# Two-block sequence model with convolution, attention and product-key expert retrieval

A Trainium2 kernel in Tile, and a series of changes to it. Each change is traced through the code, then its result is given.

Weights are streamed from HBM into `raw` tiles, and `split` turns each half into a rounded high part and a low remainder in F32R, so that `mm3` and `mm3s` form near-fp32 products from three matmuls. The slots for these parts come from pools that the list in `ring` names in turn, and the products use eight PSUM banks, `acc0` to `acc3` and `bank0` to `bank3`. The first block mixes tokens and applies an MLP; the second runs attention and pooling, projects through `wout2`, and prepares `hs` and `h` for the product-key search. The expert stage computes 128 blocks of `expert_in` into `wt0` and `wt1`, scatters the gates in, and sums the `v` products into `y` before the last norm. Tile orders everything by the accesses to each tile and by slot release, with `tc.keep_in_program_order` and `tc.issue_after` adding order at chosen places.

## The inputs

The reference program's inputs, by name, type and shape:

~~~text
x: float32 [1, 256, 1024]
norm_mix_pre: float32 [1024]
norm_mix_post: float32 [1024]
norm_mlp_pre: float32 [1024]
norm_mlp_post: float32 [1024]
w_in: float32 [1024, 3600]
b_gates: float32 [16]
conv_w: float32 [3, 2560]
conv_b: float32 [2560]
mlstm_norm_w: float32 [512]
hyena_norm_w: float32 [512]
filt_w1: float32 [33, 64]
filt_b1: float32 [64]
filt_w2: float32 [64, 64]
filt_b2: float32 [64]
filt_w3: float32 [64, 64]
filt_b3: float32 [64]
filt_w4: float32 [64, 2048]
filt_freq: float32 [3, 64]
filt_bias: float32 [2, 512]
w_out: float32 [1024, 1024]
w_mlp_in: float32 [1024, 4096]
w_mlp_out: float32 [4096, 1024]
c_2: float32 [1, 1024]
w_ada_2: float32 [1, 1024, 6144]
b_ada_2: float32 [1, 6144]
norm1_g_2: float32 [1, 1024]
w_in_2: float32 [1, 1024, 2048]
pool_w_2: float32 [1, 4, 128, 128]
pool_scale_2: float32 [1, 512]
w_out_2: float32 [1, 1024, 1024]
norm2_g_2: float32 [1, 1024]
peer_wq_2: float32 [1, 1024, 2048]
peer_subkeys_2: float32 [1, 2, 128, 128]
peer_u_2: float32 [1, 16384, 1024]
peer_v_2: float32 [1, 16384, 1024]
final_g_2: float32 [1024]
~~~

## The kernel

This version passes the check below. Parts that the changes do not touch are left out, as marked.

~~~python
import math
from contextlib import ExitStack
import numpy as np
import concourse.bass as bass
import concourse.tile as tile
from concourse import mybir
F32 = mybir.dt.float32
F32R = mybir.dt.float32r
I32 = mybir.dt.int32
U32 = mybir.dt.uint32
BF = mybir.dt.bfloat16
F16 = mybir.dt.float16
AF = mybir.ActivationFunctionType
OP = mybir.AluOpType
AX = mybir.AxisListType
S = 256
D = 1024
EPS = 1e-6
MAGIC = 12582912.0
RSQRT = (0.6758666038513184, 520012000.0, 1.6168338060379028, 2.0819191932678223, 1.9504718780517578)
NEG = -1e30
GATE = 32768.0
NBLK = 128
LEAD = 40
SEARCH = 1.72
PACE = 2.8
WARM = 32
LAST = 3
SCRATCH = 48
_COLS = {}
def _cols_layout():
    if not _COLS:
        at = 0
        for name, n in (("mix_pre", 8), ("cw0", 20), ("cw1", 20), ("cw2", 20), ("cb", 20),
# ... lines 35 to 39 left out
CHUNKS = (("conv", 10), ("mv", 2), ("mo", 2), ("wout", 4), ("w1", 16), ("w2", 16),
          ("qkvu", 8), ("wout2", 4), ("wq", 8))
def kernel_body(tc, A, out):
    nc = tc.nc
    V, SC, G, PE = nc.vector, nc.scalar, nc.gpsimd, nc.tensor
    PS = bass.MemoryType.PSUM
# ... lines 46 to 50 left out
    with ExitStack() as top:
        res = top.enter_context(tc.tile_pool(name="res", bufs=1))
        actp = top.enter_context(tc.tile_pool(name="actp", bufs=1))
        tiny = top.enter_context(tc.tile_pool(name="tiny", bufs=2))
        xstack = ExitStack()
        xp = xstack.enter_context(tc.tile_pool(name="xp", bufs=1))
        pacc = top.enter_context(tc.tile_pool(name="pacc", bufs=1, space=PS))
        rings = [3, 0, 0, 0]
        def cycle(i, names):
            rings[i] += 1
            return pacc.tile([128, 512], F32, name=names[rings[i] % len(names)])
        def bank():
            return cycle(1, [f"bank{i}" for i in range(rings[0])])
        def hbank():
            return cycle(2, ("acc0", "acc1"))
        def mbank():
            return cycle(3, ("acc2", "acc3", "bank3"))
        turn = [0]
        def aux():
            turn[0] += 1
            return pacc.tile([128, 512], F32, name=f"acc{turn[0] % 4}")
        x = [xp.tile([128, D], F32, name=f"x{t}") for t in range(2)]
        cols = res.tile([128, colmap["all"][1]], F32, name="cols")
        cst = res.tile([128, 128], F32, name="cst")
# ... lines 75 to 79 left out
        def col(name, i):
            a, _ = colmap[name]
            return cols[:, a + i:a + i + 1]
        ident = cst
        zero = res.tile([128, 1], F32, name="zero")
        V.memset(zero, 0.0)
        ones = res.tile([128, 128], F32R, name="ones")
        V.memset(ones.bitcast(F32), 1.0)
        def rsqrt(dst, ss, n, scale):
            v = tiny.tile([128, 8], F32, name="rs_v")[:, :n]
            t = tiny.tile([128, 8], F32, name="rs_t")[:, :n]
            k, m, c1, c2, c3 = RSQRT
            V.tensor_scalar(v, ss, -k * scale if isinstance(scale, float) else scale, -k * EPS, op0=OP.mult, op1=OP.add)
            V.tensor_scalar(dst.bitcast(I32), v.bitcast(I32), -0.5, m, op0=OP.mult, op1=OP.add)
            if n == 1:
# ... lines 95 to 100 left out
            def square():
                V.tensor_mul(t, dst, dst)
                V.tensor_mul(t, t, v)
# ... lines 104 to 108 left out
        def sum_squares(src, scr):
            ss = tiny.tile([128, 3], F32, name="ss")
            if isinstance(src, (list, tuple)):
                for i in range(2):
                    SC.activation(scr[:, 512 * i:512 * i + 512], src[i], AF.Square, accum_out=ss[:, i:i + 1])
                V.tensor_add(ss[:, 2:3], ss[:, 0:1], ss[:, 1:2])
            else:
                SC.activation(scr, src, AF.Square, accum_out=ss[:, 2:3])
            return ss[:, 2:3]
        def row_rstd(src, scr):
            r = tiny.tile([128, 1], F32, name="rstd")
            rsqrt(r, sum_squares(src, scr), 1, 1.0 / D)
            return r
        def act_tile():
            act_tile.t = actp.tile([128, 8, 2, 256], F32R, name="act")
            return act_tile.t[:, :, 0, :], act_tile.t[:, :, 1, :]
# ... lines 125 to 137 left out
        def bcast(name, t):
            a = A[name]
            nc.sync.dma_start(t, bass.AP(tensor=a.tensor, offset=a.offset, ap=[[0, 128], [1, a.shape[-1]]]))
            return t
        streams = ExitStack()
        raw = streams.enter_context(tc.tile_pool(name="raw", bufs=3, side="right"))
        whl = streams.enter_context(tc.tile_pool(name="whl", bufs=4, side="right"))
        more = ExitStack()
        whl2 = more.enter_context(tc.tile_pool(name="whl2", bufs=2, side="right"))
        ring = [0, [whl] * 4 + [whl2] * 2]
        rawring = [0, [raw] * 3]
        def load(name, i, cuts=1):
            pool = rawring[1][rawring[0] % len(rawring[1])]
            rawring[0] += 1
            r = pool.tile([128, 2048], F32, name="raw")
            n = 2048 // cuts
            for c in range(0, 2048, n):
                nc.sync.dma_start(r[:, c:c + n], A["ws"][base[name] + i][:, c:c + n])
            return r
        def split(r, half, eng=V, keep=lambda ins: ins):
            pool = ring[1][ring[0] % len(ring[1])]
            ring[0] += 1
            h = pool.tile([128, 1024], F32R, name="whi")
            l = pool.tile([128, 1024], F32R, name="wlo")
            src = r[:, half * 1024:half * 1024 + 1024]
            keep(SC.copy(h, src))
            eng.tensor_sub(l, src, h.bitcast(F32))
            return h, l
        def halves_at(hs):
            def at(c, n):
                h, l = hs[c // 1024]
                c %= 1024
                return h[:, c:c + n], l[:, c:c + n]
            return at
        def chunk(r, eng=(V, V), keep=lambda ins: ins):
            return halves_at([split(r, 0, eng[0], keep), split(r, 1, eng[1], keep)])
        def switch(ring, more=(), less=None):
            at = ring[0] % len(ring[1])
            ring[:] = 0, [p for p in ring[1][at:] + ring[1][:at] if p is not less] + list(more)
        def order_slots(*pools):
            ring[:] = 0, list(pools)
        def mm3(o, lh, ll, rh, rl, start, stop):
            PE.matmul(o, ll, rh, start=start, stop=False)
            PE.matmul(o, lh, rl, start=False, stop=False)
            PE.matmul(o, lh, rh, start=False, stop=stop)
        def mm3s(outs, terms, start=True, stop=True):
            last = len(terms) - 1
            for part in range(3):
                for i, o in enumerate(outs):
                    for k, (lh, ll, *r) in enumerate(terms):
                        PE.matmul(o, ll if part == 1 else lh, r[i][part == 2], start=start and part == 0 and k == 0,
                                  stop=stop and part == 2 and k == last)
        def chan_pair(w, act, parts=1):
# ... lines 191 to 199 left out
        silc = res.tile([128, 8], F32, name="silc")
        units = [0]
        mods = {}
        def rada():
            if ada.pool is raw:
                if not rada.rest:
                    rawring[0] += 1
                    r = raw.tile([128, 2048], F32, name="raw")
                    rada.rest = [r[:, :D], r[:, D:]]
                return rada.rest.pop(0)
            return ada.pool.tile([128, D], F32, name=ada.name)
        def ada(n):
            for v, k, r in ada.loaded:
                if k == 0:
                    mods[v] = (xp if v == 0 else fin_p if v == 5 else pm).tile([128, D], F32, name=f"mod{v}")
                    tc.keep_in_program_order(SC.copy(mods[v], zero.to_broadcast([128, D])))
                    nc.sync.dma_start(mods[v][0:1, :], A["b_ada"][:, v * D:v * D + D])
                tc.keep_in_program_order(V.scalar_tensor_tensor(mods[v], r, silc[:, k:k + 1], mods[v], op0=OP.mult,
                                                                op1=OP.add))
            ada.loaded = []
            for _ in range(min(n, 48 - units[0])):
                r = rada()
                nc.sync.dma_start(r, A["ada"][units[0]])
                ada.loaded.append((*divmod(units[0], 8), r))
                units[0] += 1
        ada.loaded, ada.name, rada.rest = [], "rada", []
        def ada_sum(v, parts):
            m = mods[v]
            h, l = parts(m)
            for n in range(2):
                p = bank()
                for i, src in enumerate((l, h)):
                    PE.matmul(p, ones, src[:, n * 512:n * 512 + 512], start=i == 0, stop=i == 1)
                SC.copy(m[:, n * 512:n * 512 + 512], p)
            if v in (1, 4):
                V.scalar_tensor_tensor(m, m, 1.0, bcast("norm1" if v == 1 else "norm2", rada()), op0=OP.add,
                                       op1=OP.mult)
        with ExitStack() as b1:
            yp = b1.enter_context(tc.tile_pool(name="yp", bufs=1))
            pas = ExitStack()
            p1 = pas.enter_context(tc.tile_pool(name="p1", bufs=1))
            s1 = pas.enter_context(tc.tile_pool(name="s1", bufs=2))
            pa = pas.enter_context(tc.tile_pool(name="pa", bufs=1))
            filt = ExitStack()
            p0 = filt.enter_context(tc.tile_pool(name="p0", bufs=1, side="right"))
            onesb = p0.tile([128, 256], BF, name="nh")
            V.memset(onesb, 1.0)
            warm = pacc.tile([128, 512], F32, name="acc1")
            def keep_warm(n):
                for i in range(n):
                    tc.keep_in_program_order(PE.matmul(warm[:, :128], onesb[:, :128], onesb[:, :128], start=i == 0,
                                                       stop=i == n - 1))
# ... lines 252 to 255 left out
            def ahead(n):
                for _ in range(n - len(ready)):
                    if order:
                        which = order.pop(0)
                        ready.append((which, chunk(loaded[which] if which in loaded else load(*which))))
            chunk0 = load(*order[0], 2)
            wgate = raw.tile([128, 2048], F32, name="raw")
            rawring[0] += 1
            hyf = p0.tile([64, 256 + 64 * 3 + 2048], F32, name="hyf")
# ... lines 265 to 268 left out
            turned = [pacc.tile([128, 512], F32, name=n) for n in ("acc2", "acc3", "bank3", "acc0")]
            for t in range(2):
                scr = p0.tile([128, D], F32, name=("ev", "od")[t])
                ss = tiny.tile([128, 3], F32, name="ss")
# ... lines 273 to 276 left out
                r = tiny.tile([128, 1], F32, name="rstd")
# ... lines 278 to 295 left out
            g = p1.tile([128, 256], F32, name="g")
            gf, ab, bc, cm, av = (p1.tile([64, 256], F32, name=n) for n in ("gf", "ab", "bc", "cm", "av"))
            aT = p1.tile([128, 2, 36], F32, name="aT")
            enm = p1.tile([128, 2, 36], F32, name="enm")
            def gates():
# ... lines 301 to 313 left out
                nm = p1.tile([64, 256], F32, name="ab")
# ... lines 315 to 328 left out
            def take(*which):
                ahead(2)
                at, w = ready.pop(0)
                assert at == which
                return w
            def conv_chunk(j, parts=1):
                later = []
                w = take("conv", j)
                for u, p in enumerate(chan_pair(w, hn, parts)):
                    i = 2 * j + u
                    first = pa.tile([128, 256], F32, name=f"cv{i}") if i < 8 else s1.tile([128, 256], F32, name="cvh")
# ... lines 340 to 348 left out
                    r = s1.tile([128, 256], F32, name="cvr", bufs=4)
# ... lines 350 to 355 left out
                    if c == 0:
                        tok[grp] = p1.tile([128, 2, 512], F32, name=f"tok{grp % 2}")
# ... lines 358 to 383 left out
            masks, fdft, window = (p0.tile([128, n], F32, name=m)
                                   for n, m in ((256, "masks"), (512, "fdft"), (1024, "window")))
            dft = p1.tile([128, 1024], F32, name="dft")
# ... lines 387 to 390 left out
            h, l = (whl.tile([128, 1024], F32R, name=n) for n in ("whi", "wlo"))
# ... lines 392 to 399 left out
            identb = p1.tile([128, 128], BF, name="identb")
            G.tensor_copy(identb, ident)
            maskb = p1.tile([128, 256], BF, name="maskb")
# ... lines 403 to 405 left out
            def sine(i):
                p = hbank()[:64, :256]
                PE.matmul(p, hyf[:, 256 + 64 * i:320 + 64 * i], prev[0], start=True, stop=True)
                arg = p0.tile([64, 256], F32, name="arg")
                V.tensor_scalar(arg, p, col("fb", i)[:64], col("freq", i)[:64], op0=OP.add, op1=OP.mult)
                kk = p0.tile([128, 256], F32, name="kk")[:64]
# ... lines 412 to 416 left out
                nh = p0.tile([64, 256], F32, name="nh")
# ... lines 418 to 420 left out
            def filters(o):
                ev, od = (p0.tile([128, 2, 512], F32, name=n) for n in ("ev", "od"))
                for t in range(2):
# ... lines 424 to 427 left out
                    kf, kb = (p0.tile([128, 512], F32, name=n) for n in ("kf", "kb"))
# ... lines 429 to 435 left out
                for i, src in enumerate((ev, od)):
# ... lines 437 to 440 left out
                    e = p0.tile([128, 512], F32, name="ek")
                    SC.copy(e, pe)
                    s0, s1_ = spec[o, 0, i], spec[o, 1, i] = [p1.tile([128, 512], F32, name=f"sp{o}{k}{i}")
# ... lines 444 to 464 left out
            pb_ = hy.enter_context(tc.tile_pool(name="pb", bufs=2, side="right"))
            def fold(z):
                sd = pb_.tile([128, 2, 512], F32, name="sd")
                V.tensor_add(sd[:, 0], z[:, 0], z[:, 1])
                V.tensor_sub(sd[:, 1], z[:, 0], z[:, 1])
                return sd
            def hyena(o, z):
                sd = fold(z)
                ab_ = pb_.tile([128, 2, 2, 512], F32, name="ab", bufs=1)
                for k in range(2):
# ... lines 475 to 478 left out
                    for i, (ka, kb) in enumerate(((kc, ks), (ks, kc))):
                        t0, t1 = (pb_.tile([128, 512], F32, name=n) for n in ("t0", "t1"))
# ... lines 481 to 491 left out
                yA = pb_.tile([128, 512], F32, name="yA", bufs=1)
                SC.copy(yA, pA)
                zz = pb_.tile([128, 2, 512], F32, name="sd")
# ... lines 495 to 497 left out
            mv = [pa.tile([128, 4, 129], F32, name=f"mv{t}") for t in range(2)]
            mo = [pa.tile([128, 512], F32, name=f"mo{t}") for t in range(2)]
# ... lines 500 to 505 left out
            def mlstm_weights(h):
# ... lines 507 to 511 left out
                for d in range(2):
# ... lines 513 to 516 left out
                    w = pa.tile([128, 384], F32, name="w", bufs=4)
# ... lines 518 to 526 left out
            def mlstm_heads(h, ws):
                hs = slice(h * 128, h * 128 + 128)
                for d in range(2):
# ... lines 530 to 538 left out
                    den = s1.tile([128, 2], F32, name="den")
# ... lines 540 to 573 left out
            for t in range(2):
                V.tensor_mul(z[:, t], z[:, t], tok[2][:, t])
                sq = pb_.tile([128, 512], F32, name="t0")
                SC.activation(sq, z[:, t], AF.Square)
                ss = s1.tile([128, 8], F32, name="hss")
                V.tensor_reduce(ss, sq.rearrange("p (g c) -> p g c", g=8), axis=AX.X, op=OP.add)
                rs = s1.tile([128, 8], F32, name="hrs")
# ... lines 581 to 583 left out
            yt_ = yp.tile([128, 8, 2, 256], F32R, name="yt")
# ... lines 585 to 587 left out
            for t in range(2):
                hm = yy[t][:, :512]
                V.tensor_mul(hm, hm, mo[t])
                sq = pb_.tile([128, 512], F32, name="t0")
                ss = s1.tile([128, 4], F32, name="gss")
# ... lines 593 to 595 left out
                rs = s1.tile([128, 4], F32, name="grs")
# ... lines 597 to 603 left out
            pm = mid.enter_context(tc.tile_pool(name="pm", bufs=1, side="right"))
            xs = [pm.tile([128, D], F32, name=f"xs{t}") for t in range(2)]
            whl3 = mid.enter_context(tc.tile_pool(name="whl3", bufs=2, side="right"))
            pe = b1.enter_context(tc.tile_pool(name="pe", bufs=1, side="right"))
            whlx = b1.enter_context(tc.tile_pool(name="whlx", bufs=4, side="right"))
            order_slots(*[whl] * 4, *[whlx] * 4, *[whl2] * 2, *[whl3] * 2)
            halves = [slice(n * 512, n * 512 + 512) for n in range(2)]
            pre = bcast("norm_mlp_pre", pe.tile([128, D], F32, name="pre"))
            gain = bcast("norm_mix_post", pe.tile([128, D], F32, name="gain"))
            for t in range(2):
                nc.sync.dma_start(x[t], A["x"][t])
            def out_proj(name, act, order, late, eng=(V, V)):
                acc = [[pacc.tile([128, 512], F32, name=f"acc{2 * t + n}") for n in range(2)] for t in range(2)]
                ws = {}
                def part(c, t):
                    if c not in ws:
                        ws[c] = chunk(load(name, c), eng)
                    s = slice(t * 128, t * 128 + 128)
                    mm3s(acc[t], [(act[0][:, 2 * c + kk, s], act[1][:, 2 * c + kk, s],
                                   *(ws[c](kk * 1024 + n * 512, 512) for n in range(2))) for kk in range(2)],
                         c == order[0], c == order[-1])
# ... lines 625 to 632 left out
            def sum_halves(src, keep=lambda ins: ins):
                ss = tiny.tile([128, 3], F32, name="ss")
                for n in range(2):
                    junk = pm.tile([128, 512], F32, name="junk", bufs=2)
                    keep(SC.activation(junk, src[n], AF.Square, accum_out=ss[:, n:n + 1]))
                V.tensor_add(ss[:, 2:3], ss[:, 0:1], ss[:, 1:2])
                return ss[:, 2:3]
            def behind(instructions):
                stack = ExitStack()
                for ins in instructions:
                    stack.enter_context(tc.issue_after(ins.ins))
                return stack
            def turned_split(src, t, h, space=None):
                ts = slice(t * 128, t * 128 + 128)
                for n in range(2):
                    p = space[n] if space else bank()
                    for k in range(4):
                        PE.transpose(p[:, k * 128:k * 128 + 128], src[:, n * 512 + k * 128:n * 512 + k * 128 + 128],
                                     ident)
                    p = p.rearrange("p (k t) -> p k t", k=4)
                    last = (SC.copy(h[0][:, 4 * n:4 * n + 4, ts], p),
                            V.tensor_sub(h[1][:, 4 * n:4 * n + 4, ts], p, h[0][:, 4 * n:4 * n + 4, ts].bitcast(F32)))
                return last
            def residual_sums(t, acc, gain, lacks):
                ss = sum_halves(acc)
                for n, s in enumerate(halves):
                    V.scalar_tensor_tensor(xs[t][:, s], acc[n], lacks[0], gain[:, s], op0=OP.mult, op1=OP.mult)
                return ss
            def residual(t, acc, gain, lacks, ss=None):
                ss = residual_sums(t, acc, gain, lacks) if ss is None else ss
                r = tiny.tile([128, 1], F32, name="rstd")
                rsqrt(r, ss, 1, lacks[1])
                for s in halves:
                    V.scalar_tensor_tensor(x[t][:, s], xs[t][:, s], r, x[t][:, s], op0=OP.mult, op1=OP.add)
# ... lines 667 to 685 left out
            def mlp_sums(t):
                ss = sum_halves(acc[t])
                for n, s in enumerate(halves):
                    V.tensor_mul(xs[t][:, s], acc[t][n], gain[:, s])
                return ss
            def mlp_input(t, ss):
                r = tiny.tile([128, 1], F32, name="rstd")
                rsqrt(r, ss, 1, 1.0 / D)
                for s in halves:
                    V.scalar_tensor_tensor(x[t][:, s], xs[t][:, s], r, x[t][:, s], op0=OP.mult, op1=OP.add)
                    done = V.tensor_mul(xs[t][:, s], x[t][:, s], pre[:, s])
                return done
# ... lines 698 to 707 left out
        with ExitStack() as b2:
            p2 = b2.enter_context(tc.tile_pool(name="p2", bufs=1))
            s2 = b2.enter_context(tc.tile_pool(name="s2", bufs=2))
            most = ExitStack()
            raw2 = most.enter_context(tc.tile_pool(name="raw2", bufs=2))
            switch(rawring, [raw2] * 2)
            ada.pool = most.enter_context(tc.tile_pool(name="ra", bufs=3))
            hlp = most.enter_context(tc.tile_pool(name="hlp", bufs=1))
            def ada_parts(m):
                h, l = (hlp.tile([128, D], F32R, name=n) for n in ("h", "l"))
                SC.copy(h, m)
                V.tensor_sub(l, m, h.bitcast(F32))
                return h, l
            gain = bcast("norm_mlp_post", p2.tile([128, D], F32, name="gain"))
            lacks = []
            def first_rms():
                for t in range(2):
                    r, k = (p2.tile([128, 1], F32, name=f"{n}{t}") for n in ("la", "lk"))
                    rsqrt(r, sum_halves([x[t][:, s] for s in halves], tc.keep_in_program_order), 1, 1.0 / D)
                    V.tensor_mul(r, r, r)
                    V.scalar_tensor_tensor(k, r, -RSQRT[0] / D, r, op0=OP.mult, op1=OP.mult)
                    lacks.append((r, k))
            def relu2(pair):
                hs = []
                for u, p in enumerate(pair):
                    rl = s2.tile([128, 256], F32, name="relu")
                    SC.activation(rl, p, AF.Relu)
                    V.scalar_tensor_tensor(rl, p, 0.0, rl, op0=OP.max, op1=OP.mult)
                    hh = s2.tile([128, 256], F32R, name=f"hh{u}", bufs=4)
                    hl = s2.tile([128, 256], F32R, name=f"hl{u}", bufs=4)
# ... lines 738 to 741 left out
            hs = [relu2(p) for p in tok_pairs([chunk(load("w1", c)) for c in range(2)], hm,
                                               lambda n: s2.tile([128, n], F32, name="turned", bufs=4))]
            acc = [[pacc.tile([128, 512], F32, name=f"acc{2 * t + n}") for n in range(2)] for t in range(2)]
            order_slots(*[whl] * 4, *[whl2] * 2, *[whl3] * 2)
            def w2_part(c, w, kk, t):
                s = slice(t * 128, t * 128 + 128)
                for n in range(2):
                    mm3(acc[t][n], hs[c][kk][0][:, s], hs[c][kk][1][:, s], *w(kk * 1024 + n * 512, 512),
                        c == 0 and kk == 0, c == 15 and kk == 1)
            ws2 = {}
            for c in range(16):
                if c == 12:
                    order_slots(*[whl3] * 2, *[whl] * 2)
                if c == 13:
# ... lines 756 to 758 left out
                    whl4 = b2.enter_context(tc.tile_pool(name="whl4", bufs=5))
# ... lines 760 to 779 left out
            def modulated(i, t):
                r = tiny.tile([128, 1], F32, name="rstd")
                ss = sum_halves([x[t][:, s] for s in halves])
                for s in halves:
                    V.tensor_mul(xs[t][:, s], x[t][:, s], mods[3 * i + 1][:, s])
                rsqrt(r, ss, 1, 1.0 / D)
                for s in halves:
                    done = V.scalar_tensor_tensor(xs[t][:, s], xs[t][:, s], r, mods[3 * i][:, s], op0=OP.mult,
                                                  op1=OP.add)
                return done
            hn = act_tile()
            residual(0, acc[0], gain, lacks[0])
            done = modulated(0, 0)
            for i in range(25, 32):
                w2_part(i // 2, ws2[i // 2], i % 2, 1)
            with behind([done]):
                ss1 = residual_sums(1, acc[1], gain, lacks[1])
            last = turned_split(xs[0], 0, hn)
# ... lines 798 to 803 left out
        with ExitStack() as b3:
            whl5 = b3.enter_context(tc.tile_pool(name="whl5", bufs=1))
            mtp = b3.enter_context(tc.tile_pool(name="mt", bufs=1))
            attn = ExitStack()
            p3 = attn.enter_context(tc.tile_pool(name="p3", bufs=1))
            s3 = attn.enter_context(tc.tile_pool(name="s3", bufs=2))
            dbias = p3.tile([128, 8, 384], F32, name="dbias")
            va = [p3.tile([128, 512], F32, name=f"va{t}") for t in range(2)]
            qk = [p3.tile([128, 256], F32, name=f"qk{i}") for i in range(8)]
            mt = [mtp.tile([128, 8, 256], F32R, name="mt_" + n) for n in ("hi", "lo")]
            ps = [bank(), bank()]
            wv = [chunk(load("qkvu", 4 + c)) for c in range(2)]
            w = chunk(load("qkvu", 0))
            turned = []
            for t in range(2):
# ... lines 819 to 821 left out
                p = pacc.tile([128, 512], F32, name=f"acc{t}")[:, :256]
                mm3s([p], [(hn[0][:, k, s], hn[1][:, k, s], w(k * 256, 256)) for k in range(8)])
                turned.append(s3.tile([128, 512], F32, name="pT"))
# ... lines 825 to 833 left out
            icnt = bcast("icnt", p3.tile([128, 1024], F32, name="icnt"))
            poolw = p3.tile([128, 4, 128], F32, name="poolw")
            nc.sync.dma_start(poolw, A["pool_w"])
            rings[0] = 2
            def among(names):
                turn[0] += 1
                return pacc.tile([128, 512], F32, name=names[turn[0] % len(names)])
            def halves_of(j, eng, evac):
                st = {}
                def step(u):
                    if u == 0:
                        st["w"] = chunk(load("qkvu", j), eng)
                    p = bank()[:, :256]
                    for k in range(8):
                        mm3(p, *st["w"](k * 256 + u * 128, 128), hn[0][:, k, :], hn[1][:, k, :], k == 0, k == 7)
                    evac(u, p)
                return [lambda: step(0), lambda: step(1)]
            def queries(j, eng):
                return halves_of(j, eng, lambda u, p: SC.copy(qk[2 * j + u], p))
            unit = {}
            def scores(t, hp, names):
                n = 128 * (t + 1)
                sp = [among(names) for _ in range(2)]
                sc = s3.tile([128, 2, 256], F32, name="sc", bufs=4)
                mx = s3.tile([128, 8], F32, name="mx", bufs=4)
# ... lines 859 to 873 left out
            def transposes(t, hp, names):
# ... lines 875 to 880 left out
                pT = s3.tile([128, 512], F32, name="pT")
# ... lines 882 to 891 left out
            def mixed(t, a, po):
                v = po[:, t * 256:t * 256 + 256].rearrange("p (h t) -> p h t", h=2)
                o = [m[:, 2 * a:2 * a + 2, t * 128:t * 128 + 128] for m in mt]
                SC.copy(o[0], v)
                V.tensor_sub(o[1], v, o[0].bitcast(F32))
            md = {}
            def pooling(g, p):
                uu = s3.tile([128, 272], F32, name="uu")
# ... lines 900 to 902 left out
                for lev in range(g + 1):
                    sh = 1 << lev
                    nx = s3.tile([128, 272], F32, name="win")
                    G.tensor_add(nx[:, 2 * sh - 1:], cur[:, 2 * sh - 1:], cur[:, sh - 1:272 - sh])
                    cur = nx
                md[g] = s3.tile([128, 256], F32, name="md")
# ... lines 909 to 921 left out
            for j in range(2):
                fill += halves_of(6 + j, (V, V), lambda u, p, j=j: pooling(2 * j + u, p))
            names = {i: ("acc1", "acc2", "acc3", "bank2", "bank3")[0 if i < 8 else 3:] for i in range(16)}
            po = [pacc.tile([128, 512], F32, name="acc0"), None]
            parts = None
            todo = {i: [] for i in range(16)}
            for m in range(8):
                hp, t = (2 * (m // 4) + m % 2, m // 2 % 2) if m >= 4 else divmod(m, 2)
                a, s1 = m // 4, m if m < 6 else m + 1
                todo[s1].append(lambda t=t, hp=hp, n=names[s1]: scores(t, hp, n))
                todo[s1 + 2].insert(0, lambda t=t, hp=hp, n=names[s1 + 2]: transposes(t, hp, n))
                todo[s1 + (3 if a == 0 else 4)].insert(0, lambda t=t, hp=hp, a=a: values(t, hp, po[a]))
                if hp % 2:
                    todo[s1 + (3 if a == 0 else 4)].insert(1, lambda t=t, a=a: mixed(t, a, po[a]))
            for g, i in enumerate((6, 7, 9, 10)):
                todo[i].append(lambda g=g: pooled(g))
            hs = {}
            def second_sums(t):
                for n, s in enumerate(halves):
                    V.tensor_mul(xs[t][:, s], acc[t][n], mods[2][:, s])
                    V.tensor_add(x[t][:, s], x[t][:, s], xs[t][:, s])
            def second(t):
                nc.scalar.dma_start(xkeep[t], x[t])
                return modulated(1, t)
            def slot_parts(m):
                h, l = (whl5.tile([128, D], F32R, name=n) for n in ("whi", "wlo"))
                SC.copy(h, m)
                V.tensor_sub(l, m, h.bitcast(F32))
                return h, l
            ada.pool = raw
            for i in range(16):
                if i < 8:
                    fill[i]()
                    if i % 2 == 0:
                        ada(2)
                    if i == 7:
                        ada(0)
                        split5 = slot_parts(mods[4])
                else:
                    if i == 8:
                        po[1] = bank()
                        order_slots(*[whl] * 2, *[whl3] * 2, whl5, whl2)
                        parts = out_proj("wout2", mt, (2, 0, 3, 1), 3)
                    if i < 12:
# ... lines 966 to 968 left out
                if i == 9:
                    ada_sum(4, lambda m: split5)
                if i == 12:
                    attn.close()
                    whl6 = b3.enter_context(tc.tile_pool(name="whl6", bufs=2))
# ... lines 974 to 976 left out
                    for j in range(2):
                        r = load("wq", j)
                        for u in range(2):
                            hs[j, u] = split(r, u)
                    third = load("wq", 2)
                    second_sums(0)
                    done = second(0)
                if i > 12:
                    acc = next(parts)
            rings[0] = 4
            with behind([done]):
                second_sums(1)
            last = turned_split(xs[0], 0, h)
            with behind(last):
                for u in range(2):
                    hs[2, u] = split(third, u)
                second(1)
                last = turned_split(xs[1], 1, h, [pacc.tile([128, 512], F32, name=f"acc{n}") for n in range(2)])
            order_slots(*[whl] * 4, *[whl2] * 2)
            wq = [halves_at([hs[j, u] for u in range(2)]) for j in range(3)]
            hT = act_tile.t
        mid.close()
        xstack.close()
        with ExitStack() as b4:
            wk = b4.enter_context(tc.tile_pool(name="wk", bufs=2))
            ex = b4.enter_context(tc.tile_pool(name="ex", bufs=4))
            exh = b4.enter_context(tc.tile_pool(name="exh", bufs=4))
            lp = b4.enter_context(tc.tile_pool(name="lp", bufs=1))
            wt1 = lp.tile([128, SCRATCH, 256], F32, name="wt1")
            IJ = lp.tile([128, 2, 256, 2], F16, name="IJ")
            GP = lp.tile([128, 2, 256, 2], F16, name="GP")
            iotaj = lp.tile([128, 64, 2], F16, name="iotaj")
# ... lines 1009 to 1011 left out
            def scratch(n, dtype=F32):
                v = room[0][:, room[1]:room[1] + n]
                room[1] += n
                assert room[1] <= SCRATCH * 256
                return v if dtype is F32 else v.bitcast(dtype)
            iota16 = scratch(128, BF).rearrange("p (a s) -> p a s", a=16)
            G.iota(iota16, pattern=[[1, 16], [0, 16]], base=0, channel_multiplier=0,
# ... lines 1019 to 1035 left out
            class InOrder:
                def __init__(self, eng):
                    self.eng = eng
                def __getattr__(self, name):
                    return lambda *a, **k: tc.keep_in_program_order(getattr(self.eng, name)(*a, **k))
            VO = InOrder(V)
            svs, sis, sifs = ([scratch(256, ty) for t in range(2)] for ty in (F32, U32, BF))
# ... lines 1043 to 1048 left out
            def top16(vals, idx, src, n):
                turns[0] += 1
                tmp = tmps[turns[0] % 2]
                VO.max(vals[:, 0:8], src)
                VO.max_index(idx[:, 0:8], vals[:, 0:8], src)
                VO.match_replace(tmp[:, :n], vals[:, 0:8], src, -3e38)
                VO.max(vals[:, 8:16], tmp[:, :n])
                VO.max_index(idx[:, 8:16], vals[:, 8:16], tmp[:, :n])
            def halves_of(t):
                return *(v[t].rearrange("p (h u s) -> p h u s", h=8, u=2) for v in (svs, sis)), sifs[t].rearrange(
                    "p (u h s x) -> p u h s x", u=2, h=8, x=2)
            searching = [True]
            def best_keys(h):
                for t in (1, 0):
                    for u in range(2):
                        top16(*(v[:, h, u] for v in halves_of(t)[:2]), key_scores[t][:, 2 * h + u, :], 128)
                        yield SEARCH
            def retrieve(t):
                searching[0] = False
                sv_, si_, sif_ = halves_of(t)
                for u in range(2):
# ... lines 1070 to 1078 left out
                yield 1.8
                searching[0] = True
                tv_, tp_, ge_ = (v.rearrange("p (h s) -> p h s", h=8) for v in (tv, tp, ge))
                for h in range(8):
                    top16(tv_[:, h], tp_[:, h], cand[:, h], 112)
                    searching[0] = h < 6
                    yield SEARCH
                VO.tensor_sub(ge_, tv_, tv_[:, :, 0:1].to_broadcast([128, 8, 16]))
# ... lines 1087 to 1131 left out
            def gate_parts(t0, src):
                VO.tensor_copy(GP[:, 0, t0:t0 + 128, :], src[:, :, None].to_broadcast([128, 128, 2]))
                VO.tensor_sub(gt, src, GP[:, 0, t0:t0 + 128, 0])
                VO.tensor_copy(GP[:, 1, t0:t0 + 128, :], gt[:, :, None].to_broadcast([128, 128, 2]))
            blocks = {name: A[name].rearrange("(b p) d -> b p d", p=128) for name in ("ut", "v")}
            def stream(name, i, eng, keep=lambda ins: ins):
                r = ex.tile([128, D], F32, name="exr")
                nc.sync.dma_start(r, blocks[name][i])
                return expert_parts(r, eng, keep)
            def expert_parts(r, eng=G, keep=lambda ins: ins):
                pool = exring[0][exring[1] % len(exring[0])]
                exring[1] += 1
                h = pool.tile([128, D], F32R, name="exh")
                keep(SC.copy(h, r))
                l = pool.tile([128, D], F32R, name="exl")
                n = D // 2 if eng is G else D
                for c in range(0, D, n):
                    eng.tensor_sub(l[:, c:c + n], r[:, c:c + n], h[:, c:c + n].bitcast(F32))
                return h, l
            later = [against_keys(j, p) for j, p in enumerate(
                tok_pairs(wq, h, scratch))]
            first, exring = [], [[exh], 0]
            for j in range(3, 8):
                with behind(last[1:]):
                    pair = chan_pair(chunk(load("wq", j), (G, G)), h)
                later.pop(0)()
                for _ in best_keys(j - 3):
                    pass
                if j > 4:
                    first.append(stream("ut", len(first), VO, tc.keep_in_program_order))
                later.append(against_keys(j, pair))
            for f in later:
# ... lines 1164 to 1166 left out
            wt0 = b4.enter_context(tc.tile_pool(name="wtp", bufs=1)).tile([128, NBLK - SCRATCH, 256], F32, name="wt0")
            wts = ((wt0, 0, NBLK - SCRATCH), (wt1, NBLK - SCRATCH, NBLK))
            def block(i):
                return wt0[:, i, :] if i < NBLK - SCRATCH else wt1[:, i - NBLK + SCRATCH, :]
            early = ExitStack()
            exring[0] = [exh] * 4 + [early.enter_context(tc.tile_pool(name="exh1", bufs=1, side="right"))]
            gps = ExitStack()
            def expert_in(i, parts, n):
                h, l = parts
                p = bank()[:, :256]
                for k in range(8):
                    s = slice(k * 128, k * 128 + 128)
                    mm3(p, h[:, s], l[:, s], hT[:, k, 0], hT[:, k, 1], k == 0, k == 7)
                w = block(i)
                if n < 256:
                    expert_in.gelu = SC.activation(w[:, n:], p[:, n:], AF.Gelu)
                if n:
                    f = wk.tile([128, 256], F32, name="f")[:, :n]
                    SC.activation(f, p[:, :n], AF.Gelu)
                    V.tensor_mul(w[:, :n], w[:, :n], f)
            def scatter(gp, t0, n):
                oij = gp.tile([128, 2, 4, 64, 2], F16, name="oij")
                og = gp.tile([128, 2, 4, 64, 2], F16, name="og")
# ... lines 1190 to 1221 left out
            for i in range(NBLK):
                if i < LEAD:
                    expert_in(i, first.pop(0), 0)
                    while len(first) < min(4, LEAD - 1 - i):
                        eng = G if searching[0] and i + len(first) not in (2, 3) else VO
                        first.append(stream("ut", i + 1 + len(first), eng))
                        spent += 1.2 * (eng is VO)
                    while spent < PACE * (i + 1) or i == LEAD - 1:
                        cost = next(todo, None)
                        if cost is None:
                            break
                        spent += cost
                else:
                    expert_in(i, stream("ut", i, G if i % 4 == 1 else V), 4 * groups)
                if i < LEAD:
                    if i == LEAD - 1:
# ... lines 1238 to 1240 left out
                        gp = gps.enter_context(tc.tile_pool(name="gp", bufs=2, side="right"))
                while groups < min(64, (i - LEAD + 1) * 64 / (NBLK - 3 - LEAD)):
                    scatter(gp, 4 * groups, i + 1)
                    groups += 1
            assert groups == 64
            gps.close()
            fin_p = b4.enter_context(tc.tile_pool(name="fin", bufs=1, side="right"))
            fin = bcast("final_g", fin_p.tile([128, D], F32, name="fin"))
            act_tile()
            ws = act_tile.t
            ws0 = fin_p.tile([128, 2, 2, 256], F32R, name="ws0")
            y = [[pacc.tile([128, 512], F32, name=f"acc{2 * a + n}") for n in range(2)] for a in range(2)]
            def gated(i):
                h, l = stream("v", i, V)
                w = ws0[:, i] if i < 2 else ws[:, i % 8]
                SC.copy(w[:, 0], block(i))
                V.tensor_sub(w[:, 1], block(i), w[:, 0].bitcast(F32))
                return h, l, w
            def add_up(i, parts, t, n):
                h, l, w = parts
                ts, s = slice(t * 128, t * 128 + 128), slice(n * 512, n * 512 + 512)
                mm3(y[t][n], w[:, 0, ts], w[:, 1, ts], h[:, s], l[:, s], i == 0, i == NBLK - 1)
            quarters = [(t, n) for t in range(2) for n in range(2)]
            ada.pool, ada.name = ex, "exr"
            for i in range(NBLK - LAST):
                if i % 8 in (0, 2) and 20 < i < 90:
                    ada(1 if i % 8 == 0 else 0)
                if i == 92:
                    ada_sum(5, expert_parts)
                parts = gated(i)
                for t, n in quarters:
                    add_up(i, parts, t, n)
            final = [(i, gated(i)) for i in range(NBLK - LAST, NBLK)]
            xt = [ex.tile([128, D], F32, name="exr") for _ in range(2)]
# ... lines 1275 to 1279 left out
            for t in range(2):
                o, of, scr = (ex.tile([128, D], F32, name="exr") for _ in range(3))
                ss = tiny.tile([128, 3], F32, name="ss")
                halves = [slice(n * 512, n * 512 + 512) for n in range(2)]
                for n, s in enumerate(halves):
                    V.scalar_tensor_tensor(o[:, s], y[t][n], 1.0 / GATE, mods[5][:, s], op0=OP.mult, op1=OP.mult)
                    V.tensor_add(o[:, s], o[:, s], xt[t][:, s])
                    SC.activation(scr[:, s], o[:, s], AF.Square, accum_out=ss[:, n:n + 1])
                    V.tensor_mul(of[:, s], o[:, s], fin[:, s])
                V.tensor_add(ss[:, 2:3], ss[:, 0:1], ss[:, 1:2])
                r = tiny.tile([128, 1], F32, name="rstd")
                rsqrt(r, ss[:, 2:3], 1, 1.0 / D)
                for n, s in enumerate(halves):
                    if n:
                        SC.activation(of[:, s], of[:, s], AF.Copy, scale=r)
                    else:
                        V.tensor_scalar(of[:, s], of[:, s], r, None, op0=OP.mult)
                    (nc.scalar if n else nc.sync).dma_start(out[0, t * 128:t * 128 + 128, s], of[:, s])
def _constants():
    f = np.float32
# ... lines 1300 to 1305 left out
    pm = [np.cos(a) + np.sin(a), np.cos(a) - np.sin(a)]
    back = lambda m: m.reshape(2, 128, 128).transpose(1, 0, 2).reshape(128, 256) / 512.0
    dft = np.concatenate([m.T for m in pm] + [back(m) for m in pm], axis=1)
    le = i[:, None] <= i[None, :]
# ... lines 1310 to 1331 left out
def kernel(**inputs):
    import concourse.bacc as _bacc
    from concourse.bass_utils import run_bass_kernel_spmd as _run
    I = {k: np.asarray(v) for k, v in inputs.items()}
    f = np.float32
    def kcols(w, c0, n):
        return w[:, c0:c0 + n].reshape(8, 128, n).transpose(1, 0, 2)
    def krows(w, kk):
        n = w.shape[0] // (128 * kk)
        return list(w.reshape(n, kk, 128, w.shape[1]).transpose(0, 2, 1, 3))
# ... lines 1342 to 1359 left out
    wg = wg.transpose(1, 0, 2).reshape(128, 1024)
    c8 = lambda v: v.reshape(-1, 128).T
    pad = lambda m: np.concatenate([m.T, np.zeros((64, m.shape[0]), f)], axis=0)
    parts = {
        "mix_pre": c8(I["norm_mix_pre"]), "cw0": c8(I["conv_w"][0]),
# ... lines 1365 to 1375 left out
    arrays = {
        "x": I["x"].reshape(2, 128, 1024), "cols": cols, **consts, "ws": ws, "wg": wg, "hyf": hyf,
        "window": window, "filt_bias": I["filt_bias"].reshape(1, 1024), "b_ada": I["b_ada_2"],
        "ada": I["w_ada_2"][0].reshape(8, 128, 6, 1024).transpose(2, 0, 1, 3).reshape(48, 128, 1024),
        **{n: I[n].reshape(1, -1) for n in ("norm_mix_post", "norm_mlp_pre", "norm_mlp_post")},
        "final_g": I["final_g_2"].reshape(1, -1), "norm1": I["norm1_g_2"], "norm2": I["norm2_g_2"],
# ... lines 1382 to 1388 left out
    args = {k: nc.dram_tensor("in_" + k, v.shape, mybir.dt.from_np(v.dtype), kind="ExternalInput").ap()
            for k, v in arrays.items()}
    out = nc.dram_tensor("out_0_dram", (1, 256, 1024), F32, kind="ExternalOutput").ap()
# ... lines 1392 to 1396 left out
~~~

## The check

Each version is built for the chip and then run in the instruction-level simulator with its race detector on. The run must end, and the outputs must be finite and agree with the reference within bounds. A version can fail by a data race (a PSUM bank conflict among them), a semaphore race, a deadlock, NaN or inf, wrong values, a read of memory that it has not written, or a refusal by the build. The simulator fills memory that was never written with NaN and refuses most reads of bytes that still belong to an earlier tile. Tile gives a tile its slot at its first write; tiles of one tag take their slots in the order in which the code first writes them, while other ready work may be reordered; a deadlock over slots is found when the kernel is built.

## Change 1, to the kernel above

~~~diff
--- before.py
+++ after.py
@@ -952,10 +952,9 @@
             for i in range(16):
                 if i < 8:
                     fill[i]()
-                    if i % 2 == 0:
+                    if i < 5:
                         ada(2)
-                    if i == 7:
-                        ada(0)
+                    if i == 6:
                         split5 = slot_parts(mods[4])
                 else:
                     if i == 8:
@@ -974,7 +973,9 @@
                     order_slots(*[whl6] * 2, *[whl] * 4, *[whl2] * 2)
                     acc = next(parts)
                     h = act_tile()
-                    for j in range(2):
+                    second_sums(0)
+                    done = second(0)
+                    for j in range(3):
                         r = load("wq", j)
                         for u in range(2):
                             hs[j, u] = split(r, u)
@@ -988,8 +989,6 @@
                 second_sums(1)
             last = turned_split(xs[0], 0, h)
             with behind(last):
-                for u in range(2):
-                    hs[2, u] = split(third, u)
                 second(1)
                 last = turned_split(xs[1], 1, h, [pacc.tile([128, 512], F32, name=f"acc{n}") for n in range(2)])
             order_slots(*[whl] * 4, *[whl2] * 2)
~~~

The change calls `ada(2)` at steps 0 to 4, runs `slot_parts(mods[4])` at step 6 without `ada(0)`, inserts `second_sums(0)` and `second(0)` before a three-chunk `wq` loop, and deletes the later `hs[2, u]` splits. Two things are to be checked: whether `mods[4]` holds all its units when `slot_parts` reads it, and whether `x[0]` receives its `acc[0]` term exactly once.

`ada(n)` folds the units loaded by the call before it, then loads `n` more. Steps 0 to 3 load units 32 to 39, the eight of `mods[4]`, and step 4 folds the last two, so `mods[4]` is complete at step 6. `second_sums(0)` now stands both before the loop and after `third = load("wq", 2)`: `x[0]` gains its term twice, a second fault, of values, which the build does not see.

The build stops first. Step 4 also loads units 40 and 41, halves of one `raw` tile, and the next `ada` call is at `i` = 24 of the `v` loop. It writes `mods[5]` in `fin_p`, opened after `gps.close()` and all 128 `expert_in` calls.

`act` 16, `ex` 16, `exh` 32, `wt1` 48 and `wt0` 80 KiB make 192; with `raw`'s 24 and a little over 8 for `res`, `tiny`, `wk`, `IJ`, `GP` and `iotaj` they pass even the 224 active by the Trainium skill, "SBUF — State Buffer". So `wt0` lies over `raw`, and no gelu can write it. Four banks stay full, later `expert_in` matmuls wait for a `bank` slot, `exh` and `exr` slots stay held, and the unit's reader waits behind them all.

Verdict: it deadlocks.

Result: the version deadlocked.

~~~text
DeadlockException: Deadlock detected!
Tile bank3_6094 (needed by I-6095, InstMatmult from kernel.py::180) is waiting for a slot of tag 'bank3' (without tag= or offset=, a tile's tag is its name) of pool 'pacc' (bufs=1); all of that tag's slots are held by bank3_5932.
Tile bank0_6137 (needed by I-6138, InstMatmult from kernel.py::180) is waiting for a slot of tag 'bank0' (without tag= or offset=, a tile's tag is its name) of pool 'pacc' (bufs=1); all of that tag's slots are held by bank0_5970.
Tile bank1_6175 (needed by I-6176, InstMatmult from kernel.py::180) is waiting for a slot of tag 'bank1' (without tag= or offset=, a tile's tag is its name) of pool 'pacc' (bufs=1); all of that tag's slots are held by bank1_6013.
[cut]
~~~

## Change 2, to the kernel above

~~~diff
--- before.py
+++ after.py
@@ -1223,7 +1223,7 @@
                 if i < LEAD:
                     expert_in(i, first.pop(0), 0)
                     while len(first) < min(4, LEAD - 1 - i):
-                        eng = G if searching[0] and i + len(first) not in (2, 3) else VO
+                        eng = G if searching[0] and i + len(first) not in (3, 5) else VO
                         first.append(stream("ut", i + 1 + len(first), eng))
                         spent += 1.2 * (eng is VO)
                     while spent < PACE * (i + 1) or i == LEAD - 1:
~~~

The change alters the values of `i + len(first)` that send a streamed `ut` block's subtraction to `VO` instead of `G`, from 2 and 3 to 3 and 5. Two things are to be checked: whether each `exl` slot that an in-order `VO` subtraction needs is freed without work queued behind it, and whether the shifted `spent` still runs the `todo` steps in time for their readers.

`first` enters the loop with blocks 0 to 2, and the block streamed has the number `i + len(first) + 1`, so the `VO` blocks move from 3 and 4 to 4 and 6. With `exring[0]` at five entries, block 4 takes the single `exh1` slot, which has no earlier user there and which it took on `VO` before the change too. Blocks 0 to 3 hold the four `exh` slots; block 5 takes the slot of block 0 and block 6 that of block 1. Block 6 is streamed at `i` = 2, after the call `expert_in(1, ...)`, whose 24 matmuls free that slot. Those matmuls and all they read are written before block 6's subtraction, so nothing queued behind it on `VO` is needed.

`spent` grows by 1.2 at `i` = 0 and 1.2 at `i` = 2, where it grew by 2.4 at `i` = 0. A smaller `spent` draws `todo` steps no later, and from `i` = 2 the two sums agree. At `i == LEAD - 1` the loop drains `todo` to its end, and `scatter` first runs at `i` = 40. Either engine forms the same fp32 difference.

Verdict: it passes the check.

Result: the version passed the check.

## Change 3, on top of change 2

~~~diff
--- before.py
+++ after.py
@@ -21,7 +21,7 @@
 NEG = -1e30
 GATE = 32768.0
 NBLK = 128
-LEAD = 40
+LEAD = 39
 SEARCH = 1.72
 PACE = 2.8
 WARM = 32
@@ -944,7 +944,9 @@
                 nc.scalar.dma_start(xkeep[t], x[t])
                 return modulated(1, t)
             def slot_parts(m):
-                h, l = (whl5.tile([128, D], F32R, name=n) for n in ("whi", "wlo"))
+                pool = ring[1][ring[0] % len(ring[1])]
+                ring[0] += 1
+                h, l = (pool.tile([128, D], F32R, name=n) for n in ("whi", "wlo"))
                 SC.copy(h, m)
                 V.tensor_sub(l, m, h.bitcast(F32))
                 return h, l
@@ -956,7 +958,7 @@
                         ada(2)
                     if i == 7:
                         ada(0)
-                        split5 = slot_parts(mods[4])
+                        ada_sum(4, slot_parts)
                 else:
                     if i == 8:
                         po[1] = bank()
@@ -966,19 +968,16 @@
                         acc = next(parts)
                 for f in todo[i]:
                     f()
-                if i == 9:
-                    ada_sum(4, lambda m: split5)
                 if i == 12:
                     attn.close()
                     whl6 = b3.enter_context(tc.tile_pool(name="whl6", bufs=2))
                     order_slots(*[whl6] * 2, *[whl] * 4, *[whl2] * 2)
                     acc = next(parts)
                     h = act_tile()
-                    for j in range(2):
+                    for j in range(3):
                         r = load("wq", j)
                         for u in range(2):
                             hs[j, u] = split(r, u)
-                    third = load("wq", 2)
                     second_sums(0)
                     done = second(0)
                 if i > 12:
@@ -988,8 +987,6 @@
                 second_sums(1)
             last = turned_split(xs[0], 0, h)
             with behind(last):
-                for u in range(2):
-                    hs[2, u] = split(third, u)
                 second(1)
                 last = turned_split(xs[1], 1, h, [pacc.tile([128, 512], F32, name=f"acc{n}") for n in range(2)])
             order_slots(*[whl] * 4, *[whl2] * 2)
~~~

The change sets `LEAD` to 39, gives `slot_parts` its pool from `ring`, runs `ada_sum(4, slot_parts)` at step 7, and splits all three `wq` chunks in one loop. Two things are to be checked: whether the slot `slot_parts` takes is free then and released for its next user, and whether `hs[2, u]` gets `whl2` slots without waiting on work that waits on it.

At step 7, `ada(0)` has folded the last units into `mods[4]` before `ada_sum(4, slot_parts)` runs. `slot_parts` asks for `whi` and `wlo` of `[128, D]`, the shape `split` uses, so it is one more user of that pool; the slot's holder is a weight half whose matmuls are written earlier. `ada_sum` reads the pair in four matmuls within the same call, and its two `bank()` tiles are emptied by `SC.copy`, so the slot is free again without any later split. At step 8 `order_slots` restarts `ring` at 0. `modulated(1, t)`, which reads `mods[4]`, comes later.

The step-12 list has eight entries. The fourth `wout2` chunk takes two `whl6`, chunks 0 and 1 of `wq` four `whl`, and `hs[2, u]` the two `whl2`. What holds these slots is freed by matmuls of earlier chunks, of `ada_sum` and of `wout2`, including those of `wout2` from steps 13 to 15, which read `mt` and `wout2` parts only and write `acc`. None of them reads a `wq` split.

With `LEAD` = 39, `i` = 38 pops the last block of `first` and drains `todo`, and `i` = 124 gives 86 * 64 / 86 = 64 groups, so `assert groups == 64` holds.

Verdict: it passes the check.

Result: the version passed the check.

## Change 4, to the kernel above

~~~diff
--- before.py
+++ after.py
@@ -974,7 +974,7 @@
                     order_slots(*[whl6] * 2, *[whl] * 4, *[whl2] * 2)
                     acc = next(parts)
                     h = act_tile()
-                    for j in range(2):
+                    for j in range(3):
                         r = load("wq", j)
                         for u in range(2):
                             hs[j, u] = split(r, u)
~~~

The change runs the `wq` load-and-split loop for three chunks instead of two and keeps the later `third` load with its `hs[2, u]` splits. Two things are to be checked: whether the added `raw`, `whi` and `wlo` tiles find slots whose release does not depend on work behind them, and whether the final `hs[2, u]` stays intact in its slots until `tok_pairs` reads it.

The list set at step 12 has eight entries: two `whl6`, four `whl`, two `whl2`. The fourth `wout2` chunk takes the `whl6` pair, chunks 0 and 1 of `wq` the four `whl`, and the added chunk the `whl2` pair. Matmuls of earlier chunks and of `wout2` free these slots, and each `raw` tile is freed by its own two splits, so the added tiles find room.

The splits of `third` are then the ninth and tenth users and come round to `whl6`, a pool of `b3`. `b3` ends before `tok_pairs(wq, h, scratch)` reads them, and `lp` takes over the end of that memory: by the printed tiles, counted from the start of `xp`, its 12 KiB, `whl5`'s 8 and `mt`'s 16 put `whl6` at 36 to 52, and `wk`'s 2, `ex`'s 16 and `exh`'s 32 put `lp` at 50. `scratch` cuts its pieces from `wt1` in `lp`, so no piece can be written while `hs[2, u]` lives.

Three chunks and two token tiles make six products over four banks. The first two hold their banks until they move to `scratch`; the fifth and sixth need those banks, and the sixth reads `hs[2, u]`. So the release of `hs[2, u]` waits for the second product's bank, that bank for `scratch`, and `scratch` for `hs[2, u]`. The next `whl` splits and the `exr` loads stand behind this circle.

Verdict: it deadlocks.

Result: the version deadlocked.

~~~text
DeadlockException: Deadlock detected!
Tile bank0_5283 (needed by I-5284, InstMatmult from kernel.py::188) is waiting for a slot of tag 'bank0' (without tag= or offset=, a tile's tag is its name) of pool 'pacc' (bufs=1); all of that tag's slots are held by bank0_5179.
Tile bank1_5309 (needed by I-5310, InstMatmult from kernel.py::188) is waiting for a slot of tag 'bank1' (without tag= or offset=, a tile's tag is its name) of pool 'pacc' (bufs=1); all of that tag's slots are held by bank1_5205.
Tile whi_5449 (needed by I-5451, InstTensorCopy from kernel.py::163) is waiting for a slot of tag 'whi' (without tag= or offset=, a tile's tag is its name) of pool 'whl' (bufs=4); all of that tag's slots are held by whi_5012, whi_5016, whi_5358, whi_5362.
[cut]
~~~

## Change 5, to the kernel above

~~~diff
--- before.py
+++ after.py
@@ -974,7 +974,9 @@
                     order_slots(*[whl6] * 2, *[whl] * 4, *[whl2] * 2)
                     acc = next(parts)
                     h = act_tile()
-                    for j in range(2):
+                    second_sums(0)
+                    done = second(0)
+                    for j in range(3):
                         r = load("wq", j)
                         for u in range(2):
                             hs[j, u] = split(r, u)
~~~

The change inserts `second_sums(0)` and `done = second(0)` ahead of the `wq` loop and extends that loop to three chunks, leaving the lines after it as they were. Two things are to be checked: whether every slot for the `hs[2, u]` splits is freed by work that can run first, and whether `x[0]` holds its `acc[0]` times `mods[2]` term exactly once.

From `order_slots` at step 12 on, ten splits draw on a list of eight entries: two by the fourth `wout2` chunk on `whl6`, four on `whl`, two on `whl2` for `hs[2, u]` inside the loop, and two for `split(third, u)`, which wrap to `whl6`. The last pair replaces the loop's in `hs`. Its slots are freed by the `wout2` matmuls, so the splits themselves can run.

Their release cannot. `whl6` belongs to `b3`, which closes before `b4` opens `lp` over part of its memory, and `wt1` in `lp` backs `scratch`. `tok_pairs(wq, h, scratch)` forms six products, three chunks by two token tiles, with `rings[0] = 4`. Products one and two fill two of the four banks and must be emptied into `scratch`, which has to wait for `hs[2, u]`. Products five and six wait for those two banks, and the sixth is a reader of `hs[2, u]`. The circle is closed; later `whl` splits and `exr` loads queue behind it.

`second_sums(0)` also runs twice, so `x[0]` gains `acc[0]` times `mods[2]` twice. That second fault is one of values; the slot circle already ends the build.

Verdict: it deadlocks.

Result: the version deadlocked.

~~~text
DeadlockException: Deadlock detected!
Tile bank0_5308 (needed by I-5309, InstMatmult from kernel.py::188) is waiting for a slot of tag 'bank0' (without tag= or offset=, a tile's tag is its name) of pool 'pacc' (bufs=1); all of that tag's slots are held by bank0_5204.
Tile bank1_5334 (needed by I-5335, InstMatmult from kernel.py::188) is waiting for a slot of tag 'bank1' (without tag= or offset=, a tile's tag is its name) of pool 'pacc' (bufs=1); all of that tag's slots are held by bank1_5230.
Tile whi_5474 (needed by I-5476, InstTensorCopy from kernel.py::163) is waiting for a slot of tag 'whi' (without tag= or offset=, a tile's tag is its name) of pool 'whl' (bufs=4); all of that tag's slots are held by whi_5037, whi_5041, whi_5383, whi_5387.
[cut]
~~~

## Change 6, on top of change 3

~~~diff
--- before.py
+++ after.py
@@ -944,9 +944,7 @@
                 nc.scalar.dma_start(xkeep[t], x[t])
                 return modulated(1, t)
             def slot_parts(m):
-                pool = ring[1][ring[0] % len(ring[1])]
-                ring[0] += 1
-                h, l = (pool.tile([128, D], F32R, name=n) for n in ("whi", "wlo"))
+                h, l = (whl5.tile([128, D], F32R, name=n) for n in ("whi", "wlo"))
                 SC.copy(h, m)
                 V.tensor_sub(l, m, h.bitcast(F32))
                 return h, l
~~~

The change makes `slot_parts` take its `whi` and `wlo` tiles from `whl5` again instead of from the next pool in `ring`, with `ada_sum(4, slot_parts)` still at step 7. Two things are to be checked: whether `ada_sum`'s matmuls free the single `whl5` slots before the `wout2` split that needs them, and whether the splits around step 7 get free slots with `ring` not advanced.

`whl5` has `bufs=1`, so one `whi` and one `wlo` slot. `slot_parts` writes them at step 7, and `ada_sum` reads them in the same call with four matmuls, `l` then `h` for each of two `bank()` tiles. Those matmuls need only `ones`, the two parts and two banks, one emptied by `fill[7]` and one by `pooled(1)`, which is written later in step 7 but needs nothing of theirs. The next `whl5` user is the fifth entry of the list set at step 8, the first half of the third `wout2` chunk. Its write waits for the four matmuls and for the `V.tensor_sub` that reads `h`, and none of these waits for anything of `wout2`.

`fill[7]()` runs before `slot_parts`, so its matmuls use slots already drawn from `ring`. After it, `order_slots(*[whl] * 2, *[whl3] * 2, whl5, whl2)` at step 8 sets the index to 0, so a missing advance of one is forgotten there: `wout2` draws `whl`, `whl`, `whl3`, `whl3`, `whl5`, `whl2` in any case. The pool that `slot_parts` leaves alone has one user fewer, and no later split depends on that user. `mods[4]` receives the same sum.

Verdict: it passes the check.

Result: the version passed the check.

## Change 7, to the kernel above

~~~diff
--- before.py
+++ after.py
@@ -974,13 +974,12 @@
                     order_slots(*[whl6] * 2, *[whl] * 4, *[whl2] * 2)
                     acc = next(parts)
                     h = act_tile()
-                    for j in range(2):
+                    second_sums(0)
+                    done = second(0)
+                    for j in range(3):
                         r = load("wq", j)
                         for u in range(2):
                             hs[j, u] = split(r, u)
-                    third = load("wq", 2)
-                    second_sums(0)
-                    done = second(0)
                 if i > 12:
                     acc = next(parts)
             rings[0] = 4
@@ -988,8 +987,6 @@
                 second_sums(1)
             last = turned_split(xs[0], 0, h)
             with behind(last):
-                for u in range(2):
-                    hs[2, u] = split(third, u)
                 second(1)
                 last = turned_split(xs[1], 1, h, [pacc.tile([128, 512], F32, name=f"acc{n}") for n in range(2)])
             order_slots(*[whl] * 4, *[whl2] * 2)
~~~

The change moves `second_sums(0)` and `second(0)` ahead of the `wq` loop, and splits the third chunk inside that loop instead of later behind `last`. Two things are to be checked: whether `acc[0]` is complete and `x[0]` updated once at the new position, and whether the `hs[2, u]` splits get `whl2` slots that `wout2` matmuls can free without waiting on those splits.

At step 12 `acc = next(parts)` runs before `h = act_tile()`. `second_sums(0)` moves from behind the `wq` loads and splits to the line after `h`, and no `next(parts)` stands between the two places, so `acc[0]` has received the same matmuls at both. The old calls are deleted: `x[0]` gains `acc[0]` times `mods[2]` once, and then `second(0)` stores `x[0]` to `xkeep[0]` and modulates it. `done` is set before `behind([done])` uses it, and the `wq` splits touch neither `x` nor `xs`.

The list at step 12 holds two `whl6`, four `whl` and two `whl2`. The fourth `wout2` chunk uses two entries and the six `wq` splits the other six, so `hs[0, u]` and `hs[1, u]` lie in `whl`, `hs[2, u]` in `whl2`, and nothing wraps to `whl6`, which closes with `b3`. The holders of these slots are earlier chunks, freed by matmuls into `acc` or older banks. The `wout2` matmuls of steps 13 to 15 read `mt` and their own parts and no `wq` split, so they can run first. The `whl` and `whl2` pools remain in use after `b3`, so `tok_pairs` reads intact parts.

Verdict: it passes the check.

Result: the version passed the check.
